# A change to a kernel

A Trainium2 kernel in raw Bass. Each change is traced through the code before it is run; then its result is given, and at the end why.

## The inputs

From the reference program:

~~~python
D_MODEL = 1024
BATCH = 1
SEQ = 512
DEPTH = 2
CONV_CH = D_MODEL // 2
CONV_WIDTH = 31
DIFF_HEADS = 4
DIFF_HEAD_DIM = (D_MODEL // 2) // DIFF_HEADS // 2
DIFF_QK = 2 * DIFF_HEADS * DIFF_HEAD_DIM
DIFF_V = DIFF_HEADS * 2 * DIFF_HEAD_DIM
ROPE_THETA = 500000.0
ROT_DIM = DIFF_HEAD_DIM // 4
GDN_HEADS = 4
GDN_HEAD_DIM = (D_MODEL // 2) // GDN_HEADS
GDN_W = GDN_HEADS * GDN_HEAD_DIM
GDN_CONV = 4
GDN_CHUNK = 64
FOX_HEADS = 4
FOX_HEAD_DIM = (D_MODEL // 2) // FOX_HEADS
FOX_W = FOX_HEADS * FOX_HEAD_DIM
Q_BLOCK = 128
D_FF = ((8 * D_MODEL + 3 * 256 - 1) // (3 * 256)) * 256
EVEN_IN = 2 * CONV_CH + 2 * DIFF_QK + DIFF_V
ODD_IN = 4 * GDN_W + 2 * GDN_HEADS + 3 * FOX_W + FOX_HEADS
MIX_W = CONV_CH + DIFF_V
kernel_name = 'hybrid_conformer_diffattn_gdn_fox'
~~~

The reference program's inputs, by name, type and shape:

~~~text
x: float32 [1, 512, 1024]
mix_norm_w: float32 [2, 1024]
ffn_norm_w: float32 [2, 1024]
final_norm_w: float32 [1024]
w_in_even: float32 [1, 1024, 2560]
conv_w: float32 [1, 31, 512]
conv_b: float32 [1, 512]
conv_ln_w: float32 [1, 512]
conv_ln_b: float32 [1, 512]
lambda_q1: float32 [1, 64]
lambda_k1: float32 [1, 64]
lambda_q2: float32 [1, 64]
lambda_k2: float32 [1, 64]
diff_subln_w: float32 [1, 128]
gdn_conv_w: float32 [1, 4, 1536]
w_in_odd: float32 [1, 1024, 3596]
gdn_a_log: float32 [1, 4]
gdn_dt_bias: float32 [1, 4]
gdn_norm_w: float32 [1, 128]
fox_forget_bias: float32 [1, 4]
w_out: float32 [2, 1024, 1024]
w_gate: float32 [2, 1024, 2816]
w_up: float32 [2, 1024, 2816]
w_down: float32 [2, 2816, 1024]
~~~

## The kernel

This version passes the check below. Parts that the changes do not touch are left out, as marked.

~~~python
import math
import numpy as np
import concourse.bass as bass
from concourse import mybir
P = 128
S = 512
D = 1024
NB = S // P
KD = D // P
FF = 2816
KF = FF // P
H = 4
TAPS, GTAPS = 31, 4
TILE = 1024
BIG = -1.0e30
T_IN0 = 0
T_OUT0 = T_IN0 + 20
T_GU0 = T_OUT0 + KD
T_DN0 = T_GU0 + 2 * KF
T_IN1 = T_DN0 + KF
T_OUT1 = T_IN1 + 29
T_GU1 = T_OUT1 + KD
# ... lines 23 to 25 left out
E_OUT0 = E_IN0 + 20
E_GU0 = E_OUT0 + KD
E_DN0 = E_GU0 + 2 * KF
E_IN1 = E_DN0 + KD
E_OUT1 = E_IN1 + 28
E_GU1 = E_OUT1 + KD
# ... lines 32 to 39 stand in the diff
V_CONVB = V_CONVW + 4 * TAPS + 4
V_LNW = V_CONVB + 4
V_LNB = V_LNW + 4
V_SUBLN = V_LNB + 4
V_GCONV = V_SUBLN + 1
V_GNORM = V_GCONV + 12 * GTAPS
# ... lines 46 to 52 stand in the diff
PAD, REP = TAPS - 1, S + 4 * TAP_STEPS - 4
LAG = 6
FILL_STEPS = 75
# ... lines 56 to 58 left out
def odd_tile(e):
    return T_IN1 + e + (1 if e >= HEAD_TILE else 0)
# ... lines 61 to 65 left out
QK_TILE_1 = T_IN0 + 5
def slot_tile(n):
    return T_IN0 + 6 + n - sum(s[0] == "c" for s in SLOTS[:n])
# ... lines 69 to 77 stand in the diff
        last = SLOTS[n - 1] if n else ("q", 1)
        after = [[], [], [], []]
        if last[0] == "q":
            after[0].append(("rope", last[1]))
        if last[0] == "g" and last[2] == 1:
            after[0].append(("gate", last[1]))
        if 3 <= n < 17:
            after[1].append(("diff_t", n - 3))
        if 2 <= n < 17:
            after[1].append(("diff_w", n - 2))
        if last[0] != "c":
            after[1].append(("lo", QK_TILE_1 + RING if not n else slot_tile(n - 1) + RING))
# ... lines 90 to 101 left out
        for part in range(4):
# ... lines 103 to 120 left out
def fox_order():
    order = [("fox_cb", 0), ("fox_s", 0), ("fox_s", 1), ("fox_m", 0), ("fox_m", 1)]
# ... lines 123 to 134 left out
def odd_order():
# ... lines 136 to 145 left out
    order = [("l2", 0), ("tok", 6)] + first + [("tok", 7)]
# ... lines 147 to 157 left out
    norm = [("norm_sq", 0), ("norm_sum", 0), ("norm_ms", 0), ("norm_root", 0), ("norm_rec", 0), ("norm_bc", 0)] + [
# ... lines 159 to 167 left out
def shape_constants():
# ... lines 169 to 180 left out
    half = 8
# ... lines 182 to 193 left out
def build(nc, x_d, w_d, vec_d, row_d, const_d, rope_d, out_d):
# ... lines 195 to 200 left out
    def at(name, shape, dt, offset):
        t = nc.alloc_sbuf_tensor_at(name, [P] + list(shape), dt, offset=offset)
        return t, offset + (int(np.prod(shape)) * size[dt] + 31) // 32 * 32
    base = 16512
    xT, p = at("xT", [KD, S], f32, base)
    raw, p = at("raw", [RAW, TILE], f32, p)
    wring, p = at("wring", [RING, 2, TILE], f32r, p)
    at_H = p
    HH, p = at("HH", [KD, 2, S], f32r, p)
    consts, p = at("consts", [5 + len(LEVELS), P], f32, p)
# ... lines 211 to 216 stand in the diff
    at_small = p
    at_A = p = (p + 2848 + 127) // 128 * 128
    AA, p = at("AA", [KF, 2, S], f32r, p)
# ... lines 220 to 227 left out
    lam, q = at("lam", [8], f32, q)
# ... lines 229 to 252 left out
    rope, q = at("rope", [2 * S + P], f32, q)
    ub1, q = at("ub1", [PAD + S + 2], f32, q)
    reps, q = at("reps", [GROUPS, REP], f32, q)
# ... lines 256 to 261 stand in the diff
    pbuf, q = at("pbuf", [2, 2, S], f32, q)
    wbuf, q = at("wbuf", [2, S], f32, q)
    ub0, q = at("ub0", [PAD + S + 2], f32, q)
    assert q <= at_A + 4 * 2 * S * 4
    ub = (ub0, ub1)
    cw, _ = at("cw", [4 * GROUPS * TAP_STEPS, 32], f32, at_A + 4 * 2 * S * 4)
# ... lines 268 to 271 left out
    oT, osq = qk[:, 0:H], qk[:, H:2 * H]
# ... lines 273 to 283 left out
    cin, _ = at("cin", [S + GTAPS - 1], f32, at_A)
    hrow, _ = at("hrow", [S], f32, at_z)
# ... lines 286 to 288 left out
    G5, _ = at("G5", [5, H, P], f32, at_work)
    gbufs = [[G8[:, n] for n in range(6)], [G8[:, 6], G8[:, 7]] + [G5[:, n] for n in range(4)]]
    St_b = G5[:, 4]
    gsq, _ = at("gsq", [H, S], f32, at_work)
    outT, _ = at("outT", [KD, S], f32, at_H)
# ... lines 294 to 299 left out
    PS = nc.alloc_psum_tensor("PS", [P, 8, S], f32)
    ident, cums, ones = consts[:, 0], consts[:, 1], consts[:, 2]
# ... lines 302 to 307 left out
    def blk(b):
        return slice(b * P, (b + 1) * P)
    def hd(ps_bank):
        return PS[:, ps_bank].rearrange("p (h c) -> p h c", h=H)
    def vcol(n):
        return vec[:, n:n + 1]
    def conv_bank(c):
        return 2 + SLOTS.index(("c", c)) % 2
    sems = {}
    def sem(name):
        if name not in sems:
            sems[name] = nc.alloc_semaphore(name)
# ... lines 320 to 333 stand in the diff
    down_done = sem("down_done")
    out_done = sem("out_done")
    dchain = sem("dve_chain")
    UNITS = [(h, i) for h in range(H) for i in range(NB)]
    FINAL = 4
    QK_BANK = [4, 5] + [2 + n % 2 for n, s in enumerate(SLOTS) if s[0] == "q"]
    QK_TILE = [T_IN0 + 4, T_IN0 + 5] + [slot_tile(n) for n, s in enumerate(SLOTS) if s[0] == "q"]
# ... lines 341 to 343 left out
    SUB_COLS = ((0, 12), (12, 16))
    FOX_T, FOX_V = 2, 3
    block = nc.Block()
# ... lines 347 to 361 stand in the diff
            sp.wait_ge(sem("gated"), c + 1)
            if c in (1, 2):
                sp.wait_ge(sem("conv_mm"), c)
            elif c == 3:
                sp.wait_ge(tile_used, T_OUT0)
            dst = reps3 if c == 3 else reps
# ... lines 368 to 378 stand in the diff
                replicate(REPLICATE_AFTER.index(t))
        with sp.Fori(UNROLLED // RING, N_TILES // RING) as r:
            for j in range(RING):
                behind = (j - RAW) % RING
                done = r if j < RAW else r + 1
                sp.wait_ge(hi_ready[behind], done)
                sp.wait_ge(lo_ready[behind], done)
                src = w_d[bass.ds(r * RING + j, 1)].rearrange("a p c -> (a p) c")
                sp.dma_start(raw[:, j % RAW], src).then_inc(raw_loaded[j % RAW], 16)
        for t in range(N_TILES // RING * RING, N_TILES):
# ... lines 389 to 399 stand in the diff
    def _(pool):
        def lo(t):
            pool.wait_ge(hi_ready[t % RING], slot_round(t))
            if t >= RING:
# ... lines 404 to 431 stand in the diff
            if e == HEAD_TILE - 1:
                lo(T_IN1 + HEAD_TILE + RING)
        pool.wait_ge(sem("gdn_scalars"), 1)
        nc.gpsimd.memset(St_b, 0.0).then_inc(sem("state_zero"), 1)
        for kind, a in odd_order():
            if kind == "evac":
                lo(odd_tile(a) + RING)
            if kind == "gdn":
# ... lines 440 to 443 left out
                    nc.gpsimd.tensor_tensor(vtok[:, i], vtok[:, i], per_head(beta[:, i]), ALU.mult).then_inc(gdn_pool[st], 1)
                if b == STEP_W:
                    pool.wait_ge(gdn_mm[st], j * PE_STEPS + STEP_W - 1)
# ... lines 447 to 483 stand in the diff
        def ffn(s, tg, eg, last):
            g0 = KF * s
            with act.Fori(0, KF // 2) as r:
                for c in range(2):
                    done = r * 2 + (g0 + c + 1)
                    act.wait_ge(evacuated, r * RING + (eg + 2 * c + 1))
                    nc.scalar.activation(gbuf[:, c], gbuf[:, c], ACT.Silu).then_inc(sem("gate_silu"), 1)
                    for u in range(2):
                        j = 2 * c + u
                        t = tg + RING + j
                        if u:
# ... lines 495 to 501 stand in the diff
            whole = KF // RING - (1 if last else 0)
# ... lines 503 to 517 stand in the diff
                act.wait_ge(sem("diff_max"), u + 1)
                if u >= 2 and m == 0:
# ... lines 520 to 522 left out
                                     accum_out=asum[:, u % 2, m:m + 1]).then_inc(sem("diff_exp"), 1)
        def wt_copy(u, sem_t, sem_c, dst, bank, sem_pv):
# ... lines 525 to 528 left out
            nc.scalar.activation(dst[:, h % 2, 0:i + 1, blk(i)],
                                 PS[:, bank, 0:(i + 1) * P].rearrange("p (j c) -> p j c", c=P),
                                 ACT.Copy).then_inc(sem(sem_c), 1)
        for kind, a in even_order():
            if kind == "qk" and a == (0, 0):
                act.wait_ge(sem("masks_loaded"), 16)
                nc.scalar.activation(mask16[:, 0], ident, ACT.Copy).then_inc(sem("mask16"), 1)
                nc.scalar.activation(mask16[:, 1], cmask, ACT.Copy).then_inc(sem("mask16"), 1)
# ... lines 537 to 540 left out
            elif kind == "v_evac":
                act.wait_ge(sem("lam_sum"), 1)
                nc.scalar.activation(lam[:, 4:6], PS[:, 6, 0:2], ACT.Exp).then_inc(sem("lam_exp"), 1)
            elif kind == "qk_evac":
                hi(QK_TILE[a] + RING)
            elif kind == "gate_evac":
                c, m = SLOTS[a][1:]
                hi(slot_tile(a) + RING)
                if m:
                    act.wait_ge(evacuated, slot_tile(a) + 1)
                    nc.scalar.activation(sqb[:, c % 2], sqb[:, c % 2], ACT.Sigmoid).then_inc(sem("gate_sig"), 1)
            elif kind == "conv_evac":
                act.wait_ge(sem("conv_mm"), a + 1)
                nc.scalar.activation(cacc[:, a], PS[:, conv_bank(a)], ACT.Identity, bias=vcol(V_CONVB + a)).then_inc(sem("conv_done"), 1)
# ... lines 555 to 558 left out
            elif kind == "diff_v":
                act.wait_ge(sem("diff_pv"), a + 1)
                nc.scalar.activation(oT[:, a], PS[:, DIFF_V], ACT.Copy)
                nc.scalar.activation(osq[:, a], PS[:, DIFF_V], ACT.Square).then_inc(sem("diff_osq"), 1)
            elif kind == "ln_centre":
                act.wait_ge(sem("ln_centred"), a + 1)
                nc.scalar.activation(lnsq[:, a], cacc[:, a], ACT.Square).then_inc(sem("ln_sq"), 1)
# ... lines 566 to 568 left out
            elif kind == "conv_silu":
                act.wait_ge(sem("ln_scaled"), a + 1)
                nc.scalar.activation(ytmp[:, a], cacc[:, a], ACT.Silu, bias=vcol(V_LNB + a),
                                     scale=vcol(V_LNW + a)).then_inc(sem("y_tmp"), 1)
                act.wait_ge(sem("y_tmp"), a + 1)
                nc.scalar.activation(AA[:, 4 + a, 0], ytmp[:, a], ACT.Copy).then_inc(sem("y_hi"), 1)
            elif kind == "sub_root":
                g = slice(*SUB_COLS[a])
                act.wait_ge(sem("stat_ms"), a + 1)
                nc.scalar.activation(ost[:, 0, g], ost[:, 0, g], ACT.Sqrt).then_inc(sem("stat_root"), 1)
            elif kind == "sub_hi":
                act.wait_ge(sem("y_scaled"), a + 1)
                nc.scalar.activation(AA[:, a, 0], oT[:, a], ACT.Copy).then_inc(sem("y_hi"), 1)
# ... lines 582 to 594 stand in the diff
        def tok_copy(m):
            act.wait_ge(sem("tok_t"), m + 1)
            nc.scalar.activation((ktok, vtok)[m // 4][:, :, m % 4], PS[:, 4 + m % 2].rearrange("p (b c) -> p b c", b=NB),
                                 ACT.Copy).then_inc(sem("tok_ready"), 1)
        for e in range(12):
            if e < HEAD_TILE:
                hi(odd_tile(e) + RING)
            if e == HEAD_TILE - 1:
                hi(T_IN1 + HEAD_TILE + RING)
            if e >= HEAD_TILE:
                hi(odd_tile(e) + RING)
# ... lines 606 to 616 left out
            nc.scalar.activation(dst, hbuf[:, e % 2], ACT.Silu).then_inc(sem("gsilu"), 1)
            if e < 8:
# ... lines 619 to 621 left out
                nc.scalar.activation(sqb[:, e % 2], dst, ACT.Square).then_inc(sem("gsq"), 1)
            if e == 6:
# ... lines 624 to 626 left out
                nc.scalar.activation(beta[:], baf[:, :, 0:4], ACT.Exp, scale=-1.0).then_inc(sem("gate_exp"), 1)
# ... lines 628 to 660 left out
        def fox_exp(u):
# ... lines 662 to 665 left out
            nc.scalar.activation(fbuf[:, u % 2, 0:n], tbuf[:, u % 2, 0:n], ACT.Exp, bias=amax[:, 0, u % 2:u % 2 + 1],
                                 scale=-1.0, accum_out=asum[:, 0, u % 2:u % 2 + 1]).then_inc(sem("fox_exp"), 1)
        for kind, a in odd_order():
# ... lines 669 to 677 left out
            elif kind == "z_silu":
                act.wait_ge(evacuated, E_IN1 + 24 + a + 1)
# ... lines 680 to 684 left out
            elif kind == "fox_v":
                act.wait_ge(sem("fox_pv"), a + 1)
                nc.scalar.activation(AA[:, a, 0], PS[:, FOX_V], ACT.Copy).then_inc(sem("fox_hi"), 1)
            elif kind == "norm_sq":
# ... lines 689 to 691 left out
                for h in range(H):
                    nc.scalar.activation(gsq[:, h], qT[:, h], ACT.Square).then_inc(sem("gdn_osq"), 1)
# ... lines 694 to 696 left out
            elif kind == "norm_hi":
                act.wait_ge(sem("gy_ready"), a + 1)
                nc.scalar.activation(AA[:, 4 + a, 0], qT[:, a], ACT.Copy).then_inc(sem("y_hi"), 1)
# ... lines 700 to 712 stand in the diff
        V = nc.vector
        seq = [0]
        def link(ins):
# ... lines 716 to 733 stand in the diff
        def residual(n, e, bank):
            V.tensor_tensor(xT[:, n], xT[:, n], PS[:, bank], ALU.add).then_inc(evacuated, 1)
            dve.wait_ge(evacuated, e + 1)
        def ffn(s, tg, eg, last):
            with dve.Fori(0, KF // 2) as r:
                for c in range(2):
                    cnt = r * 2 + (KF * s + c + 1)
                    for u, buf in enumerate((gbuf, ubuf)):
                        dve.wait_ge(tile_used, r * RING + (tg + 2 * c + u + 1))
                        V.tensor_tensor(buf[:, c], PS[:, 2 * c + u], rstd[:], ALU.mult).then_inc(evacuated, 1)
                    dve.wait_ge(evacuated, r * RING + (eg + 2 * c + 2))
                    for u in range(2):
# ... lines 746 to 750 left out
                        dve.wait_ge(hi_ready[t % RING], r + slot_round(t))
                        V.tensor_tensor(wring[:, t % RING, 1], raw[:, t % RAW], wring[:, t % RING, 0].bitcast(f32),
                                        ALU.subtract).then_inc(lo_ready[t % RING], 1)
                        if u == 0:
                            dve.wait_ge(sem("ffn_hi"), cnt)
                            V.tensor_tensor(AA[:, bass.ds(r * 2 + c, 1), 1].rearrange("p a b -> p (a b)"), ubuf[:, c],
                                            AA[:, bass.ds(r * 2 + c, 1), 0].rearrange("p a b -> p (a b)").bitcast(f32),
                                            ALU.subtract).then_inc(sem("ffn_lo"), 1)
            td = tg + 2 * KF
            whole = KF // RING - (1 if last else 0)
            with dve.Fori(0, whole) as r:
                for j in range(RING):
                    t = td + RING + j
                    dve.wait_ge(hi_ready[t % RING], r + slot_round(t))
                    V.tensor_tensor(wring[:, t % RING, 1], raw[:, t % RAW], wring[:, t % RING, 0].bitcast(f32),
                                    ALU.subtract).then_inc(lo_ready[t % RING], 1)
            for t in range(td + RING + whole * RING, td + KF + (0 if last else RING - LATE)):
# ... lines 768 to 774 stand in the diff
                if n < KD - 1:
                    dve.wait_ge(down_done, (s // 2 - 1) * (KD - 1) + n + 1)
# ... lines 777 to 809 stand in the diff
            dve.wait_ge(rope_loaded, 16)
            dve.wait_ge(sem("rope_mm"), j + 1)
            dst = qk[:, j // 2 + 4 * (j % 2)]
            V.tensor_tensor(dst, hbuf[:, j % 2], rope[:, 0:S], ALU.mult)
            V.tensor_tensor(sqb[:, j % 2], PS[:, QK_BANK[j]], rope[:, S:2 * S], ALU.mult).then_inc(sem("rope_sin"), 1)
            dve.wait_ge(sem("rope_sin"), j + 1)
            V.tensor_tensor(dst, dst, sqb[:, j % 2], ALU.add).then_inc(sem("qk_ready"), 1)
        def diff_max(u):
            n = (u % NB + 1) * P
            dve.wait_ge(sem("diff_s"), u + 1)
            bank = 4 + 2 * (u % 2)
            V.tensor_reduce(amax[:, u % 2], PS[:, bank:bank + 2, 0:n], AX.X, ALU.max, negate=True).then_inc(sem("diff_max"), 1)
        def diff_combine(u):
            n = (u % NB + 1) * P
            dve.wait_ge(sem("diff_exp"), 2 * u + 2)
# ... lines 825 to 829 left out
            V.scalar_tensor_tensor(wbuf[:, u % 2, 0:n], pbuf[:, u % 2, 1, 0:n], arec[:, u % 2, 1:2],
                                   pbuf[:, u % 2, 0, 0:n], ALU.mult, ALU.add).then_inc(sem("diff_w"), 1)
        def y_lo(k, chunk, src):
            dve.wait_ge(sem("y_hi"), k)
            V.tensor_tensor(AA[:, chunk, 1], src, AA[:, chunk, 0].bitcast(f32), ALU.subtract).then_inc(y_ready, 1)
# ... lines 835 to 840 left out
        for kind, a in even_order():
# ... lines 842 to 847 left out
            elif kind == "v_evac":
# ... lines 849 to 851 left out
                dve.wait_ge(tile_used, 4)
                for b in range(NB):
                    V.tensor_scalar(vtk[:, b], PS[:, b], rtok[:, b:b + 1], None, ALU.mult).then_inc(evacuated, 1)
# ... lines 855 to 947 left out
        dve.wait_ge(sem("cin_zero"), 1)
        for e in range(12):
            bank = e % 4
# ... lines 951 to 958 left out
            for k in range(1, GTAPS):
                ins = V.scalar_tensor_tensor(hbuf[:, e % 2], cin[:, k:k + S], vcol(V_GCONV + GTAPS * e + k), hbuf[:, e % 2],
# ... lines 961 to 976 left out
        def gdn(i, k):
# ... lines 978 to 983 left out
            def product(step):
                dve.wait_ge(gdn_mm[st], j * PE_STEPS + step + 1)
# ... lines 986 to 1044 left out
        def rest(kind, a):
# ... lines 1046 to 1053 left out
            elif kind == "fox_v":
                dve.wait_ge(sem("fox_hi"), a + 1)
                V.tensor_tensor(AA[:, a, 1], PS[:, FOX_V], AA[:, a, 0].bitcast(f32), ALU.subtract).then_inc(sem("fox_y"), 1)
            elif kind == "norm_ms":
                dve.wait_ge(sem("stat_mm"), 3)
                V.tensor_scalar(ost[:, 0], PS[:, 4, 0:16], 1.0 / P, 1e-6, ALU.mult, ALU.add).then_inc(sem("stat_ms"), 1)
# ... lines 1060 to 1069 left out
        for kind, a in odd_order():
# ... lines 1071 to 1076 left out
            elif kind == "l2":
                dve.wait_ge(sem("l2_mm"), 8)
                V.tensor_scalar(l2s[:].rearrange("p a b -> p (a b)"), PS[:, 7, 0:32], 1e-6, None, ALU.add).then_inc(sem("l2_ms"), 1)
# ... lines 1080 to 1086 left out
            else:
                rest(kind, a)
        out_proj(3, T_OUT1, E_OUT1)
# ... lines 1090 to 1098 stand in the diff
            return nc.tensor.matmul(out, lhsT, rhs, start=start, stop=stop)
        def product(out, w, x, start, stop):
            mm(out, w[0], x[0], start, False)
            mm(out, w[0], x[1], False, False)
            return mm(out, w[1], x[0], False, stop)
        def wpair(slot, cols):
            return wring[:, slot, 0, cols], wring[:, slot, 1, cols]
        def arrived(t):
            pe.wait_ge(hi_ready[t % RING], slot_round(t))
            pe.wait_ge(lo_ready[t % RING], slot_round(t))
        def stationary(t, e, src, feed=None):
            arrived(t)
            if e >= 4:
                pe.wait_ge(evacuated, e - 3)
            for k in range(KD):
                if feed is not None:
                    pe.wait_ge(h_ready, feed + k + 1)
                last = product(PS[:, e % 4], wpair(t % RING, blk(k)), (src[:, k, 0], src[:, k, 1]), k == 0, k == KD - 1)
            last.then_inc(tile_used, 1)
        def moving(t0, j, e0):
            arrived(t0 + j)
            for m in range(2):
                k = 2 * j + m
                w = wpair((t0 + j) % RING, slice(m * S, (m + 1) * S))
                for b in range(NB):
                    if k == 0:
                        pe.wait_ge(evacuated, e0 + b - 3)
                    last = product(PS[:, (e0 + b) % 4], (HH[:, k, 0, blk(b)], HH[:, k, 1, blk(b)]), w, k == 0, k == KD - 1)
            last.then_inc(tile_used, 1)
# ... lines 1128 to 1131 left out
        def norm_stats(s, bank):
            pe.wait_ge(ssq_done, 7 * (s + 1))
            for b in range(NB):
                last = token_sum(PS[:, bank, b:b + 1], ssq[:, blk(b)])
            last.then_inc(norm_sum, 1)
        def norm_spread(s, bank):
            pe.wait_ge(norm_tok, s + 1)
            for b in range(NB):
                last = spread(PS[:, bank, blk(b)], rtok[:, b:b + 1])
            last.then_inc(norm_bc, 1)
        def diff_scores(u):
# ... lines 1143 to 1145 left out
                pe.wait_ge(sem("diff_exp"), 2 * (u - 1))
            for m in range(2):
                bank = 4 + 2 * (u % 2) + m
                part = slice(64 * m, 64 * m + 64)
                mm(PS[:, bank, 0:n], qk[part, h, blk(i)], qk[part, 4 + h, 0:n], True, False)
            for m in range(2):
                bank = 4 + 2 * (u % 2) + m
# ... lines 1153 to 1163 left out
        def bank_free(n):
            if n < 2:
                pe.wait_ge(evacuated, 4)
                return
            before = SLOTS[n - 2]
            if before[0] == "g":
                pe.wait_ge(evacuated, slot_tile(n - 2) + 1)
# ... lines 1171 to 1174 left out
        def tile_part(t, bank, part):
            for k in (2 * part, 2 * part + 1):
                last = product(PS[:, bank], wpair(t % RING, blk(k)), (HH[:, k, 0], HH[:, k, 1]), k == 0, k == KD - 1)
            if part == 3:
# ... lines 1179 to 1198 stand in the diff
                    arrived(QK_TILE[j])
                    if j >= 2:
                        bank_free(SLOTS.index(("q", j)))
                tile_part(QK_TILE[j], QK_BANK[j], part)
            elif kind == "val_gate":
                n, part = a
                if part == 0:
                    arrived(slot_tile(n))
                    bank_free(n)
                tile_part(slot_tile(n), 2 + n % 2, part)
            elif kind == "conv":
                c, part = a
# ... lines 1211 to 1221 left out
            elif kind == "rope":
                pe.wait_ge(rope_loaded, 16)
                pe.wait_ge(evacuated, QK_TILE[a] + 1)
                mm(PS[:, QK_BANK[a]], rope[:, 2 * S:], hbuf[:, a % 2]).then_inc(sem("rope_mm"), 1)
# ... lines 1226 to 1262 left out
                pe.wait_ge(sem("diff_exp"), 30 + 2 * a)
# ... lines 1264 to 1297 left out
        def out_proj(t0, e0, slots, ready):
            def part(n, some):
# ... lines 1300 to 1316 left out
        def ffn(s, tg, eg, norm):
# ... lines 1318 to 1323 left out
            with pe.Fori(1, KF // 2) as r:
                for j in range(RING):
                    t = tg + j
                    slot = t % RING
                    pe.wait_ge(hi_ready[slot], r + slot_round(t))
                    pe.wait_ge(lo_ready[slot], r + slot_round(t))
                    pe.wait_ge(evacuated, r * RING + (eg + j - 3))
                    for k in range(KD):
                        last = product(PS[:, j], wpair(slot, blk(k)), (HH[:, k, 0], HH[:, k, 1]), k == 0, k == KD - 1)
                    last.then_inc(tile_used, 1)
            td = tg + 2 * KF
            pe.wait_ge(evacuated, eg + 2 * KF)
            for k in range(RING):
# ... lines 1337 to 1340 left out
                last.then_inc(tile_used, 1)
            with pe.Fori(1, KF // RING) as r:
                for j in range(RING):
                    t = td + j
                    pe.wait_ge(hi_ready[t % RING], r + slot_round(t))
                    pe.wait_ge(lo_ready[t % RING], r + slot_round(t))
# ... lines 1347 to 1350 left out
                    last.then_inc(tile_used, 1)
# ... lines 1352 to 1355 left out
            for n in range(KD):
                for k in rest:
                    last = product(PS[:, n], wpair((td + k) % RING, blk(n)), (AA[:, k, 0], AA[:, k, 1]), False, k == KF - 1)
                    if n == KD - 1:
                        last.then_inc(tile_used, 1)
# ... lines 1361 to 1363 left out
        def tok_transpose(m):
            pe.wait_ge(sem("gsilu"), m + 5)
            if m >= 2:
                pe.wait_ge(sem("tok_ready"), m - 1)
            src = kT[:, m] if m < H else sqb[:, m % 2]
# ... lines 1369 to 1379 stand in the diff
                for k in range(KD):
                    last = product(PS[:, 6], wpair((T_IN1 + HEAD_TILE) % RING, blk(k)), (HH[:, k, 0], HH[:, k, 1]), k == 0, k == KD - 1)
                last.then_inc(tile_used, 1)
            if e == HEAD_TILE + 1:
                pe.wait_ge(small_loaded, 16)
                pe.wait_ge(sem("head_rows"), 1)
                mm(PS[:, 6, 64:76], ones[0:1, :], rowv[0:1, :])
# ... lines 1387 to 1492 left out
        for kind, a in odd_order():
# ... lines 1494 to 1594 left out
~~~

## The check

Each version is built for the chip and then run in the instruction-level simulator with its race detector on. The run must end, and the outputs must be finite and agree with the reference within bounds. A version can fail by a data race, a semaphore race, a deadlock, NaN or inf, wrong values, a read of memory that it has not written, or a refusal by the build. The simulator fills memory that was never written with NaN and refuses most reads of bytes that still belong to an earlier tile.

## Change 1, to the kernel above

~~~diff
--- before.py
+++ after.py
@@ -32,8 +32,8 @@
 E_DN1 = E_GU1 + 2 * KF
 HEAD_TILE = 4
 RING = 4
-HI_AFTER = (1, 3, 5, 7)
 RAW = 2
+FIRST = 4
 LATE = KF % RING
 V_NORM = 0
 V_CONVW = 40
@@ -46,7 +46,6 @@
 V_LAM = V_GNORM + 1
 V_STACK = V_LAM + 4
 N_VEC = V_STACK + 32
-OUT_DVE = 5
 GROUPS, SHIFTS, TAP_STEPS = 4, 4, 8
 REPLICATE_AFTER = (13, 19, 23, 25)
 UNROLLED = 28
@@ -69,9 +68,9 @@
 def even_order():
     order = []
     for j in range(4):
-        order += [("cw", j), ("norm", 0), ("v", j)] if j == 3 else [("v", j), ("cw", j)]
-    order.append(("v_evac", 0))
-    order += [("qk", (0, part)) for part in range(4)] + [("qk_evac", 0)]
+        order += [("v", j), ("cw", j)]
+    order += [("norm", 0), ("qk", (0, 0)), ("norm_bc", 0), ("v_evac", 0)]
+    order += [("qk", (0, part)) for part in range(1, 4)] + [("qk_evac", 0)]
     order += [("qk", (1, 0)), ("qk", (1, 1)), ("rope", 0), ("qk", (1, 2)), ("qk", (1, 3)), ("qk_evac", 1)]
     for n, slot in enumerate(SLOTS):
         kind = slot[0]
@@ -211,6 +210,7 @@
     at_work = p
     hbuf, p = at("hbuf", [2, S], f32, p)
     sqb, p = at("sqb", [2, S], f32, p)
+    squares, _ = at("squares", [4, S], f32, at_work)
     ssq, p = at("ssq", [S], f32, p)
     rstd, p = at("rstd", [S], f32, p)
     vec, p = at("vec", [N_VEC], f32, p)
@@ -256,6 +256,7 @@
     cacc, q = at("cacc", [4, S], f32, q)
     qk, q = at("qk", [8, S], f32, q)
     vtk, q = at("vtk", [NB, S], f32, q)
+    first_raw, _ = at("first_raw", [FIRST - RAW, TILE], f32, q)
     WT, q = at("WT", [2, NB, S], f32, q)
     assert q <= TOP, (q, TOP)
     q = at_A
@@ -320,14 +321,22 @@
         return sems[name]
     def slot_round(t):
         return t // RING + 1
-    x_loaded = [sem(f"x_loaded{n}") for n in range(4)]
+    def raw_count(t):
+        return 16 * (t // RAW + 1 if t < RAW else t // RAW)
+    def raw_tile(t):
+        return first_raw[:, t - RAW] if RAW <= t < FIRST else raw[:, t % RAW]
+    def raw_before(t):
+        return t - FIRST if t < FIRST + RAW else t - RAW
+    x_loaded = [sem(f"x_loaded{n}") for n in range(5)]
+    X_PART = (0, 1, 2, 2, 3, 3, 4, 4)
+    first_loaded = [sem(f"first_loaded{n}") for n in range(FIRST - RAW)]
     gdn_mm, gdn_act, gdn_dve, gdn_pool = [[sem(f"gdn{n}_{e}") for n in range(2)] for e in ("products", "act", "dve", "pool")]
     const_loaded, vec_loaded, rope_loaded, small_loaded = map(sem, ("const_loaded", "vec_loaded", "rope_loaded", "small_loaded"))
     raw_loaded = [sem(f"raw_loaded{n}") for n in range(RAW)]
     hi_ready = [sem(f"hi_ready{n}") for n in range(RING)]
     lo_ready = [sem(f"lo_ready{n}") for n in range(RING)]
     tile_used, evacuated = sem("tile_used"), sem("evacuated")
-    feed_mul, feed_hi, feed_sq, ssq_done, h_ready = map(sem, ("feed_mul", "feed_hi", "feed_sq", "ssq_done", "h_ready"))
+    feed_hi, feed_sq, ssq_done, h_ready = map(sem, ("feed_hi", "feed_sq", "ssq_done", "h_ready"))
     norm_sum, norm_ms, norm_sqrt, norm_tok, norm_bc, norm_rstd = map(
         sem, ("norm_sum", "norm_ms", "norm_sqrt", "norm_tok", "norm_bc", "norm_rstd"))
     y_ready = sem("y_ready")
@@ -347,15 +356,19 @@
     block.__enter__()
     @block.sync
     def _(sp):
-        def load_x(n):
-            sp.dma_start(xT[:, 2 * n:2 * n + 2], x_d[:, 2 * n:2 * n + 2]).then_inc(x_loaded[n], 16)
+        def load_x(part):
+            n0, n1 = X_PART.index(part), KD - X_PART[::-1].index(part)
+            sp.dma_start(xT[:, n0:n1], x_d[:, n0:n1]).then_inc(x_loaded[part], 16)
         sp.dma_start(vec[:], vec_d).then_inc(vec_loaded, 16)
         load_x(0)
         sp.dma_start(raw[:, 0], w_d[0]).then_inc(raw_loaded[0], 16)
         load_x(1)
+        load_x(2)
         sp.dma_start(raw[:, 1], w_d[1]).then_inc(raw_loaded[1], 16)
-        for n in range(2, 4):
-            load_x(n)
+        load_x(3)
+        sp.dma_start(first_raw[:, 0], w_d[2]).then_inc(first_loaded[0], 16)
+        load_x(4)
+        sp.dma_start(first_raw[:, 1], w_d[3]).then_inc(first_loaded[1], 16)
         sp.dma_start(consts[:, 0:3].rearrange("p a b -> p (a b)"), const_d[:, 0:3 * P]).then_inc(const_loaded, 16)
         sp.dma_start(rowv[0:1, :], row_d).then_inc(small_loaded, 16)
         def replicate(c):
@@ -368,11 +381,11 @@
             for sh in range(SHIFTS):
                 for g in range(GROUPS):
                     sp.dma_start(dst[32 * sh:32 * sh + 32, g], ub[c % 2][32 * g:32 * g + 32, sh:sh + REP]).then_inc(sem(f"replicated{c}"), 16)
-        for t in range(RAW, UNROLLED):
-            sp.wait_ge(hi_ready[(t - RAW) % RING], slot_round(t - RAW))
-            sp.wait_ge(lo_ready[(t - RAW) % RING], slot_round(t - RAW))
+        for t in range(FIRST, UNROLLED):
+            sp.wait_ge(hi_ready[raw_before(t) % RING], slot_round(raw_before(t)))
+            sp.wait_ge(lo_ready[raw_before(t) % RING], slot_round(raw_before(t)))
             sp.dma_start(raw[:, t % RAW], w_d[t]).then_inc(raw_loaded[t % RAW], 16)
-            if t == RING - 1:
+            if t == FIRST + RAW - 1:
                 sp.dma_start(rope[:], rope_d).then_inc(rope_loaded, 16)
                 sp.dma_start(consts[:, 3:].rearrange("p a b -> p (a b)"), const_d[:, 3 * P:]).then_inc(sem("masks_loaded"), 16)
             if t in REPLICATE_AFTER:
@@ -389,11 +402,8 @@
             sp.wait_ge(hi_ready[(t - RAW) % RING], slot_round(t - RAW))
             sp.wait_ge(lo_ready[(t - RAW) % RING], slot_round(t - RAW))
             sp.dma_start(raw[:, t % RAW], w_d[t]).then_inc(raw_loaded[t % RAW], 16)
-        for n in (0, 1, 5, 2, 3, 6, 4, 7):
-            if n < OUT_DVE:
-                sp.wait_ge(sem("out_ready"), n + 1)
-            else:
-                sp.wait_ge(sem("out_ready_pool"), n - OUT_DVE + 1)
+        for n in range(KD):
+            sp.wait_ge(sem("out_ready"), n + 1)
             sp.dma_start(out_d[:, n], outT[:, n]).then_inc(out_done, 16)
         sp.wait_ge(out_done, 16 * KD)
     @block.gpsimd
@@ -404,28 +414,9 @@
                 pool.wait_ge(tile_used, t - RING + 1)
             nc.gpsimd.tensor_tensor(wring[:, t % RING, 1], raw[:, t % RAW], wring[:, t % RING, 0].bitcast(f32),
                                     ALU.subtract).then_inc(lo_ready[t % RING], 1)
-        def add_squares(s, n):
-            if n == 0:
-                return
-            pool.wait_ge(feed_sq, KD * s + n + 1)
-            if n == 1:
-                if s:
-                    pool.wait_ge(norm_sum, s)
-                nc.gpsimd.tensor_tensor(ssq[:], sqb[:, 0], sqb[:, 1], ALU.add).then_inc(ssq_done, 1)
-            else:
-                pool.wait_ge(ssq_done, 7 * s + n - 1)
-                nc.gpsimd.tensor_tensor(ssq[:], ssq[:], sqb[:, n % 2], ALU.add).then_inc(ssq_done, 1)
-        for n in range(KD):
-            add_squares(0, n)
         for u in ub:
             nc.gpsimd.memset(u[:, 0:PAD], 0.0).then_inc(sem("pad_zero"), 1)
             nc.gpsimd.memset(u[:, PAD + S:], 0.0).then_inc(sem("pad_zero"), 1)
-        for n in range(KD):
-            if n < 4:
-                lo(T_OUT0 + RING + n)
-            add_squares(1, n)
-        for n in range(KD):
-            add_squares(2, n)
         nc.gpsimd.memset(cin[:, 0:GTAPS - 1], 0.0).then_inc(sem("cin_zero"), 1)
         for e in range(12):
             lo(odd_tile(e) + RING)
@@ -447,37 +438,29 @@
                     nc.gpsimd.tensor_tensor(gbufs[st][3], ktok[:, i], per_head(kscal[:, 1, i]), ALU.mult).then_inc(gdn_pool[st], 1)
                     pool.wait_ge(gdn_pool[st], j * POOL_STEPS + 2)
                     nc.gpsimd.tensor_tensor(ktok[:, i], ktok[:, i], per_head(kscal[:, 2, i]), ALU.mult).then_inc(gdn_pool[st], 1)
-        for n in range(KD):
-            if n < 4:
-                lo(T_OUT1 + RING + n)
-            add_squares(3, n)
-        for n in range(KD):
-            add_squares(4, n)
-        for n in range(OUT_DVE, KD):
-            pool.wait_ge(evacuated, E_DN1 + n + 1)
-            nc.gpsimd.tensor_scalar(outT[:, n], xT[:, n], vcol(V_NORM + KD * FINAL + n), None, ALU.mult).then_inc(sem("out_weighted"), 1)
-        pool.wait_ge(sem("out_weighted"), KD - OUT_DVE)
-        pool.wait_ge(norm_rstd, FINAL + 1)
-        for n in range(OUT_DVE, KD):
-            nc.gpsimd.tensor_tensor(outT[:, n], outT[:, n], rstd[:], ALU.mult).then_inc(sem("out_ready_pool"), 1)
     @block.scalar
     def _(act):
         def hi(t):
-            act.wait_ge(raw_loaded[t % RAW], 16 * (t // RAW + 1))
+            if RAW <= t < FIRST:
+                act.wait_ge(first_loaded[t - RAW], 16)
+            else:
+                act.wait_ge(raw_loaded[t % RAW], raw_count(t))
             if t >= RING:
                 act.wait_ge(tile_used, t - RING + 1)
-            nc.scalar.activation(wring[:, t % RING, 0], raw[:, t % RAW], ACT.Copy).then_inc(hi_ready[t % RING], 1)
-        def feed(s, n):
-            if s < FINAL:
-                act.wait_ge(feed_mul, KD * s + n + 1)
-                nc.scalar.activation(HH[:, n, 0], hbuf[:, n % 2], ACT.Copy).then_inc(feed_hi, 1)
-            else:
-                act.wait_ge(evacuated, E_DN1 + n + 1)
-            if n >= 2:
-                act.wait_ge(ssq_done, 7 * s + max(n - 2, 1))
+            nc.scalar.activation(wring[:, t % RING, 0], raw_tile(t), ACT.Copy).then_inc(hi_ready[t % RING], 1)
+        def feed_hi_(s, n):
+            nc.scalar.activation(HH[:, n, 0], xT[:, n], ACT.Copy, scale=vcol(V_NORM + KD * s + n)).then_inc(feed_hi, 1)
+        def feed_square(s, n):
+            if n >= 4:
+                act.wait_ge(ssq_done, 7 * s + max(n - 4, 1))
             elif s:
                 act.wait_ge(ssq_done, 7 * s)
-            nc.scalar.activation(sqb[:, n % 2], xT[:, n], ACT.Square).then_inc(feed_sq, 1)
+            nc.scalar.activation(squares[:, n % 4], xT[:, n], ACT.Square).then_inc(feed_sq, 1)
+        def feed(s, n, e0):
+            act.wait_ge(evacuated, e0 + n + 1)
+            if s < FINAL:
+                feed_hi_(s, n)
+            feed_square(s, n)
         def norm_root(s):
             act.wait_ge(norm_ms, s + 1)
             nc.scalar.activation(nst[:], nst[:], ACT.Sqrt).then_inc(norm_sqrt, 1)
@@ -495,7 +478,7 @@
                             act.wait_ge(sem("ffn_mul"), done)
                             nc.scalar.activation(AA[:, bass.ds(r * 2 + c, 1), 0].rearrange("p a b -> p (a b)"),
                                                  ubuf[:, c], ACT.Copy).then_inc(sem("ffn_hi"), 1)
-                        act.wait_ge(raw_loaded[t % RAW], r * (16 * RING // RAW) + 16 * (t // RAW + 1))
+                        act.wait_ge(raw_loaded[t % RAW], r * (16 * RING // RAW) + raw_count(t))
                         act.wait_ge(tile_used, r * RING + (t - RING + 1))
                         nc.scalar.activation(wring[:, t % RING, 0], raw[:, t % RAW], ACT.Copy).then_inc(hi_ready[t % RING], 1)
             td = tg + 2 * KF
@@ -503,15 +486,24 @@
             with act.Fori(0, whole) as r:
                 for j in range(RING):
                     t = td + RING + j
-                    act.wait_ge(raw_loaded[t % RAW], r * (16 * RING // RAW) + 16 * (t // RAW + 1))
+                    act.wait_ge(raw_loaded[t % RAW], r * (16 * RING // RAW) + raw_count(t))
                     act.wait_ge(tile_used, r * RING + (t - RING + 1))
                     nc.scalar.activation(wring[:, t % RING, 0], raw[:, t % RAW], ACT.Copy).then_inc(hi_ready[t % RING], 1)
             for t in range(td + RING + whole * RING, td + KF + (0 if last else RING - LATE)):
                 hi(t)
+        act.wait_ge(vec_loaded, 16)
         for n in range(KD):
-            feed(0, n)
-            if n in HI_AFTER:
-                hi(HI_AFTER.index(n))
+            act.wait_ge(x_loaded[X_PART[n]], 16)
+            feed_hi_(0, n)
+            if n < 2:
+                act.wait_ge(raw_loaded[0], 16)
+                ins = nc.scalar.activation(wring[:, 0, 0, n * S:(n + 1) * S], raw[:, 0, n * S:(n + 1) * S], ACT.Copy)
+                ins.then_inc(hi_ready[0] if n else sem("first_hi"), 1)
+            elif n % 2 == 0:
+                hi(n // 2)
+            if n % 2:
+                feed_square(0, n - 1)
+                feed_square(0, n)
         def diff_exp(u):
             n = (u % NB + 1) * P
             for m in range(2):
@@ -582,13 +574,13 @@
         for n in range(KD):
             if n < 4:
                 hi(T_OUT0 + RING + n)
-            feed(1, n)
+            feed(1, n, E_OUT0)
             if n >= 4:
                 hi(T_OUT0 + RING + n)
         norm_root(1)
         ffn(0, T_GU0, E_GU0, False)
         for n in range(KD):
-            feed(2, n)
+            feed(2, n, E_DN0)
         for t in range(T_IN1 + RING - LATE, T_IN1 + RING):
             hi(t)
         norm_root(2)
@@ -700,13 +692,13 @@
         for n in range(KD):
             if n < 4:
                 hi(T_OUT1 + RING + n)
-            feed(3, n)
+            feed(3, n, E_OUT1)
             if n >= 4:
                 hi(T_OUT1 + RING + n)
         norm_root(3)
         ffn(1, T_GU1, E_GU1, True)
         for n in range(KD):
-            feed(4, n)
+            feed(4, n, E_DN1)
         norm_root(4)
     @block.vector
     def _(dve):
@@ -716,18 +708,28 @@
             seq[0] += 1
             ins.then_inc(dchain, 1)
             dve.wait_ge(dchain, seq[0])
-        def feed_mul_(s, n):
-            if n >= 2:
-                dve.wait_ge(h_ready, KD * s + n - 1)
-            V.tensor_scalar(hbuf[:, n % 2], xT[:, n], vcol(V_NORM + KD * s + n), None, ALU.mult).then_inc(feed_mul, 1)
         def feed_lo(s, n):
             dve.wait_ge(feed_hi, KD * s + n + 1)
-            V.tensor_tensor(HH[:, n, 1], hbuf[:, n % 2], HH[:, n, 0].bitcast(f32), ALU.subtract).then_inc(h_ready, 1)
-        def norm_finish(s, bank):
+            V.scalar_tensor_tensor(HH[:, n, 1], xT[:, n], vcol(V_NORM + KD * s + n), HH[:, n, 0].bitcast(f32),
+                                   ALU.mult, ALU.subtract).then_inc(h_ready, 1)
+        def add_square(s, n):
+            if n == 0:
+                return
+            dve.wait_ge(feed_sq, KD * s + n + 1)
+            if n == 1:
+                if s:
+                    dve.wait_ge(norm_sum, s)
+                V.tensor_tensor(ssq[:], squares[:, 0], squares[:, 1], ALU.add).then_inc(ssq_done, 1)
+            else:
+                dve.wait_ge(ssq_done, 7 * s + n - 1)
+                V.tensor_tensor(ssq[:], ssq[:], squares[:, n % 4], ALU.add).then_inc(ssq_done, 1)
+        def norm_rstd_tokens(s, bank):
             dve.wait_ge(norm_sum, s + 1)
             V.tensor_scalar(nst[:], PS[:, bank, 0:NB], 1.0 / D, 1e-6, ALU.mult, ALU.add).then_inc(norm_ms, 1)
             dve.wait_ge(norm_sqrt, s + 1)
             V.reciprocal(rtok[:], nst[:]).then_inc(norm_tok, 1)
+        def norm_finish(s, bank):
+            norm_rstd_tokens(s, bank)
             dve.wait_ge(norm_bc, s + 1)
             V.tensor_copy(rstd[:], PS[:, bank]).then_inc(norm_rstd, 1)
             dve.wait_ge(norm_rstd, s + 1)
@@ -768,7 +770,7 @@
                 lo(t)
         def lo(t):
             dve.wait_ge(hi_ready[t % RING], slot_round(t))
-            V.tensor_tensor(wring[:, t % RING, 1], raw[:, t % RAW], wring[:, t % RING, 0].bitcast(f32),
+            V.tensor_tensor(wring[:, t % RING, 1], raw_tile(t), wring[:, t % RING, 0].bitcast(f32),
                             ALU.subtract).then_inc(lo_ready[t % RING], 1)
         def down(s, td, e0):
             for n in range(KD):
@@ -777,33 +779,38 @@
                 else:
                     dve.wait_ge(tile_used, td + KF)
                 residual(n, e0 + n, n)
-                if s < FINAL:
-                    feed_mul_(s, n)
-                    if n:
+                if n:
+                    if s < FINAL:
                         feed_lo(s, n - 1)
+                    add_square(s, n - 1)
             if s < FINAL:
                 feed_lo(s, KD - 1)
+                add_square(s, KD - 1)
         def out_proj(s, t0, e0):
             for n in range(KD):
                 dve.wait_ge(tile_used, t0 + n + 1)
                 residual(n, e0 + n, (e0 + n) % 4)
-                feed_mul_(s, n)
                 if n:
                     feed_lo(s, n - 1)
-                if n >= 5:
+                    add_square(s, n - 1)
                     lo(t0 + RING + n - 1)
             feed_lo(s, KD - 1)
+            add_square(s, KD - 1)
             lo(t0 + RING + KD - 1)
         dve.wait_ge(vec_loaded, 16)
         for n in range(KD):
-            dve.wait_ge(x_loaded[n // 2], 16)
-            feed_mul_(0, n)
-            if n:
-                feed_lo(0, n - 1)
-            if n in (2, 4, 6):
-                lo(n // 2 - 1)
-        feed_lo(0, KD - 1)
-        lo(RING - 1)
+            dve.wait_ge(x_loaded[X_PART[n]], 16)
+            feed_lo(0, n)
+            if n < 2:
+                dve.wait_ge(hi_ready[0] if n else sem("first_hi"), 1)
+                half = slice(n * S, (n + 1) * S)
+                V.tensor_tensor(wring[:, 0, 1, half], raw[:, 0, half], wring[:, 0, 0, half].bitcast(f32),
+                                ALU.subtract).then_inc(lo_ready[0] if n else sem("first_lo"), 1)
+            elif n % 2 == 0:
+                lo(n // 2)
+            if n % 2:
+                add_square(0, n - 1)
+                add_square(0, n)
         V.tensor_tensor(lam[0:64, 0:1], vec[0:64, V_LAM:V_LAM + 1], vec[0:64, V_LAM + 1:V_LAM + 2], ALU.mult).then_inc(sem("lam_prod"), 1)
         V.tensor_tensor(lam[0:64, 1:2], vec[0:64, V_LAM + 2:V_LAM + 3], vec[0:64, V_LAM + 3:V_LAM + 4], ALU.mult).then_inc(sem("lam_prod"), 1)
         def rope_finish(j):
@@ -1090,9 +1097,10 @@
         norm_finish(3, 7)
         ffn(1, T_GU1, E_GU1, True)
         down(4, T_DN1, E_DN1)
-        norm_finish(4, 7)
-        for n in range(OUT_DVE):
-            V.scalar_tensor_tensor(outT[:, n], xT[:, n], vcol(V_NORM + KD * FINAL + n), rstd[:], ALU.mult, ALU.mult).then_inc(sem("out_ready"), 1)
+        norm_rstd_tokens(4, 7)
+        dve.wait_ge(norm_bc, FINAL + 1)
+        for n in range(KD):
+            V.scalar_tensor_tensor(outT[:, n], xT[:, n], vcol(V_NORM + KD * FINAL + n), PS[:, 7], ALU.mult, ALU.mult).then_inc(sem("out_ready"), 1)
     @block.tensor
     def _(pe):
         def mm(out, lhsT, rhs, start=True, stop=True):
@@ -1179,20 +1187,26 @@
                 last.then_inc(tile_used, 1)
         for kind, a in even_order():
             if kind == "v":
-                if a == 3:
-                    pe.wait_ge(const_loaded, 16)
-                    norm_stats(0, 7)
-                arrived(T_IN0 + a)
+                if a == 0:
+                    pe.wait_ge(sem("first_hi"), 1)
+                    pe.wait_ge(sem("first_lo"), 1)
+                else:
+                    arrived(T_IN0 + a)
                 for k in (2 * a, 2 * a + 1):
+                    if k == 1:
+                        arrived(T_IN0)
                     w = wpair((T_IN0 + a) % RING, slice(k % 2 * S, (k % 2 + 1) * S))
                     pe.wait_ge(h_ready, k + 1)
                     for b in range(NB):
                         last = product(PS[:, b], (HH[:, k, 0, blk(b)], HH[:, k, 1, blk(b)]), w, k == 0, k == KD - 1)
                 last.then_inc(tile_used, 1)
-                if a == 3:
-                    norm_spread(0, 7)
-                    pe.wait_ge(sem("lam_prod"), 2)
-                    mm(PS[:, 6, 0:2], ones[0:64, :], lam[0:64, 0:2]).then_inc(sem("lam_sum"), 1)
+            elif kind == "norm":
+                pe.wait_ge(const_loaded, 16)
+                norm_stats(0, 7)
+            elif kind == "norm_bc":
+                norm_spread(0, 7)
+                pe.wait_ge(sem("lam_prod"), 2)
+                mm(PS[:, 6, 0:2], ones[0:64, :], lam[0:64, 0:2]).then_inc(sem("lam_sum"), 1)
             elif kind == "qk":
                 j, part = a
                 if part == 0:
@@ -1369,11 +1383,24 @@
             for b in range(NB):
                 last = nc.tensor.transpose(PS[:, 4 + m % 2, blk(b)], src[:, blk(b)], ident)
             last.then_inc(sem("tok_t"), 1)
+        for pair in ((0, 1), (2, 3)):
+            for k in range(4):
+                for e in pair:
+                    if k == 0:
+                        arrived(T_IN1 + e)
+                        pe.wait_ge(evacuated, E_DN0 + e + 1)
+                    pe.wait_ge(h_ready, 2 * KD + k + 1)
+                    product(PS[:, e], wpair((T_IN1 + e) % RING, blk(k)), (HH[:, k, 0], HH[:, k, 1]), k == 0, False)
         for e in range(12):
-            stationary(odd_tile(e), E_IN1 + e, HH, feed=2 * KD if e == 0 else None)
+            if e < 4:
+                for k in range(4, KD):
+                    pe.wait_ge(h_ready, 2 * KD + k + 1)
+                    last = product(PS[:, e], wpair((T_IN1 + e) % RING, blk(k)), (HH[:, k, 0], HH[:, k, 1]), False, k == KD - 1)
+                last.then_inc(tile_used, 1)
+            else:
+                stationary(odd_tile(e), E_IN1 + e, HH)
             if e == 0:
                 norm_stats(2, 7)
-            if e == 1:
                 norm_spread(2, 7)
             if e == HEAD_TILE - 1:
                 arrived(T_IN1 + HEAD_TILE)
~~~

### Trace

1. The hunks, in diff order.
- Constants: `HI_AFTER` and `OUT_DVE` go, `FIRST = 4` comes.
- `even_order`: order of v, cw, norm, norm_bc, v_evac.
- Buffers: `squares` [4, S] at `at_work`, over `hbuf` and `sqb`; `first_raw` [2, TILE] at the start of `WT`.
- Helpers: `raw_count`, `raw_tile`, `raw_before`, five `x_loaded`, two `first_loaded`; `feed_mul` goes.
- SP: x in five parts, tiles 2 and 3 into `first_raw`, the unrolled loop starts at 4, and all outputs wait on `out_ready`.
- Pool: `add_squares`, the `lo` calls for T_OUT0 and T_OUT1, and the final weighting all go.
- ACT: `feed_hi_` scales xT straight into HH; squares take four slots; tile 0 is split in halves; `feed` gains `e0`.
- DVE: `feed_lo` becomes a fused op; `add_square` moves here; `lo` covers all out_proj tiles; the final output reads PS bank 7.
- PE: tile 0 starts on a half; norm is split; the first four odd tiles are interleaved over k 0..3.

2. Raw counts. Tiles 0 and 1 need 16. Tile 4 is the second load into raw[0], and `16 * (4 // 2)` = 32; tile 5 is also 32, and tile 6 is 48, the third load. SP before tile 4 waits on tile 0, before tile 5 on tile 1, before tile 6 on tile 4 (slot 0, round 2). The dynamic loop starts at r = 7 with tile 28 and waits slot 2 to reach 7, which is tile 26. The counts agree.

3. Tile 0 halves. ACT increments `first_hi` at n = 0 and `hi_ready[0]` at n = 1; DVE does the same with `first_lo` and `lo_ready[0]`. PE waits for both first halves, and at k = 1 calls `arrived(T_IN0)`. Each half is written before PE reads it.

4. `first_raw` is 2 * 1024 * 4 = 8192 bytes; `WT` is 2 * 4 * 512 * 4 = 16384 bytes, and `assert q <= TOP` after it covers both. Could the transposed weights land in it while tile 2 or 3 is still read? DVE's `lo` of these tiles waits for ACT's `hi_ready` and precedes the `diff_max` that the diff_exp chain needs. No conflict shows there.

5. Square slots. ACT at n = 4 waits `ssq_done` >= 7s + 1, set by the add that reads slots 0 and 1. At n = 5 the wait is again 1, and slot 1 is read in the same add. At n = 7 the wait is 3, which is the add of square 3. For s > 0 and n < 4 the wait is 7s. DVE adds square n-1 after residual n, so ACT's wait for an older add cannot form a cycle. At n = 1, DVE waits `norm_sum` >= s before overwriting ssq. The four slots hold.

6. Operands. The ACT Copy takes a [P, 1] scale; the Trainium skill allows per-partition pointer scales on ACTIVATE. `vec_loaded` and `x_loaded[X_PART[n]]` precede the reads. X_PART gives parts 0:1, 1:2, 2:4, 4:6, 6:8, all eight chunks. The final `scalar_tensor_tensor` has one PSUM tensor input, PS[:, 7], and one SBUF tensor; the limit of one PSUM tensor input is kept, and `norm_bc` >= 5 orders the read after PE's spread.

7. out_proj. At loop n DVE runs `lo(t0 + RING + n - 1)` for n = 1..7, and the last after the loop, so all eight tiles are covered. ACT runs `hi` of offset n before feed(n) for n < 4 and after it for n >= 4; DVE's `lo` for offset n-1 needs feed(n-1), whose `evacuated` is already given. Nothing waits in a circle.

8. The Pool queue after the removals. What stands between the pads and cin? The printed context is now contiguous:
`nc.gpsimd.memset(u[:, PAD + S:], 0.0)` and then `nc.gpsimd.memset(cin[:, 0:GTAPS - 1], 0.0).then_inc(sem("cin_zero"), 1)`.
Removed with the blocks are the waits `feed_sq` for s = 0, 1 and 2 (the last at 8 * 2 + 8 = 24), `ssq_done`, `norm_sum`, and the `lo` waits on `hi_ready` and `tile_used`. The `feed_sq` wait of 24 held this memset until norm 2, after the first FFN's last residual. Now no wait precedes it, so it runs near time zero.

9. Which bytes? `cin` is allocated at `at_A`: bytes 0..11 of each partition are cin[0:3]. `AA` also starts at `at_A`. So does `pbuf`: `q = at_A` is the line before `pbuf, q = at("pbuf", [2, 2, S], f32, q)`. The three columns are therefore pbuf[:, 0, 0, 0:3] and AA[:, 0, 0, 0:3].

10. Does anything order the memset with ACT's use of pbuf? The `diff_exp` of u = 0, m = 0 produces the attention exponentials that `diff_combine` reads from pbuf[:, 0, 0, 0:n]. The wait printed there is `diff_max`, which comes from DVE and PE. `cin_zero` is waited on in the printed code only by DVE, just before the odd loop. `pad_zero` is incremented by earlier Pool instructions, so a wait on it does not cover the cin memset. Pool's next increments are `lo_ready` for tiles of the odd layer, far later. Some ACT lines inside diff_exp are left out, but the removed ordering was on the Pool side, and cin_zero was formerly given only after the FFN, so no diff-stage wait on it could have existed. The memset and the ACT write are unordered.

11. AA in the same bytes: even-layer chunk 0 is written by `nc.scalar.activation(AA[:, a, 0], oT[:, a], ACT.Copy)`, and the FFN writes chunk 0 again at r = 0, c = 0. Neither is ordered with the memset. If the memset does finish early, these writes replace the zeros, and DVE's `dve.wait_ge(sem("cin_zero"), 1)` passes at once. On a chip the convolution taps of `cin[:, k:k + S]` would then read stale activations in the three pad columns: finite but wrong values. That is the second face of the same fault.

12. The odd start on PE. The pairs (0, 1) and (2, 3) wait `evacuated` >= E_DN0 + e + 1, freeing banks 0..3, and each accumulates in its own bank. `norm_stats(2, 7)` now follows work that needs tiles T_IN1 + 2 and + 3. ACT converts them before `norm_root(2)`. DVE's matching `lo` calls stand in lines left out, so its order against `norm_finish` is not settled here.

13. Ranking. The earliest conflict is the unguarded Pool memset of `cin` against ACT's write of `pbuf`, with no semaphore between them on any schedule. The lost zero padding would matter only in the odd layer, later. The race detector is expected to report the data race first.

Verdict before the run: it fails with a data race (chance of passing: 4 in 100).

### Result

The version failed with a data race.

~~~text
RaceCondition: Single-core race (core 0)
WRITE(pbuf_96) without proper synchronization with prior op WRITE(cin_111) which is Pool instruction #9, but this WRITE is only synchronized with Pool instructions through #4.
Prior Instruction I-352 :  PL Memset out=[dt.float32@cin_111_set:[[515, 128], [1, 3]]] mode=Const constant=0  update:S[cin_zero]++1
Current Instruction I-536 : ACT Activation wait:S[diff_max]>=1 out=[dt.float32@pbuf_96_set:[[2048, 128], [1, 128]], dt.float32@asum_69_set:[[4, 128], [1, 1]]] in=[dt.float32@PS_set+2048:[[4096, 128], [1, 128]], dt.float32@amax_68_set:[[4, 128], [1, 1]], 1, 0] func=ActivationFunctionType.Exp  update:S[diff_exp]++1
~~~

## Trying a fix

Steps 8 to 10 found it: the Memset I-352 of `cin_111`, Pool instruction #9, is unordered with ACT's I-536 write of `pbuf_96`, synchronized only through #4. Pool needs the lost `feed_sq` bound, 3 * KD = 24, before `cin`; that also covers the AA reuse of step 11.

~~~diff
--- before.py
+++ after.py
@@ -418,4 +418,5 @@
             nc.gpsimd.memset(u[:, 0:PAD], 0.0).then_inc(sem("pad_zero"), 1)
             nc.gpsimd.memset(u[:, PAD + S:], 0.0).then_inc(sem("pad_zero"), 1)
+        pool.wait_ge(feed_sq, 3 * KD)
         nc.gpsimd.memset(cin[:, 0:GTAPS - 1], 0.0).then_inc(sem("cin_zero"), 1)
         for e in range(12):
~~~

ACT gives the 24th `feed_sq` after `evacuated` reaches E_DN0 + 8, hence after the attention and the first FFN are finished with these bytes. DVE waits for `cin_zero` only after `down`, so no cycle forms, and the later increments follow on the same ACT queue. The remaining risk is a second fault hidden behind this race, in the new odd start on PE, the reuse of `squares` or the left-out lines; passing is likely. Chance of passing: 85 in 100.

The patched version deadlocked.

~~~text
DeadlockException: Deadlock detected!
simulate(): machine quiescent with 48 timeline(s) still parked — deadlock:
  core 0 I-1558: parked on SemWait { wait: SyncWait { sync_type: semaphore, id: 136, ant_name: Some("norm_ms"), wait_mode: sem_ge_imm, wait_value: Some(5), wait_reg: None }, receive_overhead_ns: 8 }
  core 0 I-3062: parked on SemWait { wait: SyncWait { sync_type: semaphore, id: 135, ant_name: Some("norm_sum"), wait_mode: sem_ge_imm, wait_value: Some(5), wait_reg: None }, receive_overhead_ns: 7 }
  core 0 I-3064: parked on DeviceAcquire { device: Engine { engine: DVE, component: WAIT_STAGE }, role: OTHER, parts: DeviceParts { mask: 65535, mode: 0 } }
  core 0 I-3066: parked on DeviceAcquire { device: Engine { engine: DVE, component: WAIT_STAGE }, role: OTHER, parts: DeviceParts { mask: 65535, mode: 0 } }
[cut]
~~~

### A second try, on top of the first

The first race is gone; it hid this fault. I-3062 waits for `norm_sum` >= 5 and I-1558 for `norm_ms` >= 5, so norm 4 never starts; the message is cut after I-3066. `norm_stats(4, 7)` likely stands behind PE's wait for `ssq_done` >= 7 * 5 = 35. Norms 0 to 3 give 28. In `down(4, T_DN1, E_DN1)` the loop adds squares only up to 6, six increments, which makes 34. The change placed the last `add_square(s, KD - 1)` under `if s < FINAL:`, false for s = FINAL = 4, so square 7 is never added. PE, DVE and ACT then wait along the chain. The repair has to add the last square for every s. `out_proj` already does so, and lowering PE's count would lose a square.

~~~diff
--- before.py
+++ after.py
@@ -787,5 +787,5 @@
             if s < FINAL:
                 feed_lo(s, KD - 1)
-                add_square(s, KD - 1)
+            add_square(s, KD - 1)
         def out_proj(s, t0, e0):
             for n in range(KD):
~~~

Norm 4 now gives seven `ssq_done`, 35 in all. The added call waits for `feed_sq` >= 40, which ACT gives after `evacuated` reaches E_DN1 + 8, already incremented by the last residual, so no cycle arises. For s = 2 nothing changes. The remaining risk is the output stage, run here for the first time, with its read of PS bank 7 and `outT` over HH; `norm_bc` >= 5 orders the bank, and passing is likely. Chance of passing: 92 in 100.

The patched version passed the check.

The patched version passed: the message of the second run is gone with the seventh add, and both hunks together pass; it was not run on a chip. The patch cures both faults. It gives up only the early start of the `cin` memset and keeps the move of the squares to DVE. The place of the final `norm_stats` call in left-out lines was a guess, marked as likely; the pass fits it.

## Why change 1 failed

The deciding rule comes from the first message: two writes to the same bytes from different engines need an order, which here only a chain of semaphore waits can give. Before the change, the last `feed_sq` wait of `add_squares(2, n)` on Pool held the memset back until the even layer and the first FFN had finished with those bytes.

The second fault falls under the rule of a wait for at least a count: it ends only if the code gives that many increments. Before the change Pool ran `add_squares(4, n)` for all n, with no condition on `FINAL`.

A chip would likely be harmed (not run): an early memset is overwritten by `pbuf` and `AA` data, `cin_zero` already stands, and the odd convolution reads that data as padding. The missing last add would also leave the final norm waiting.

The trace in hindsight. Steps 8 to 10 decided it and hold: the removed waits, the shared address, and no order with the Exp.

There is one omission. Steps 1, 5 and 7 never test `down` in the pass with s = `FINAL`, where the last `add_square` was skipped. Step 13 does not rank this hang, which the second run showed once the race was cured. On step 7: for offsets 0 to 3 ACT's `hi` comes before the feed of the same n, so the `hi_ready` wait of DVE's `lo` there does not need that feed, but `lo` stands behind `feed_lo`, which waits for it; the conclusion of step 7 stands. Step 12 left a DVE order open on left-out lines; the patches leave that code unchanged, and the patched version passed.

To carry over. When work moves off an engine, list the waits that go with it and check whether the next instruction left there writes bytes shared with another buffer. Where the moved work sits under a last-pass condition, recount its semaphore for that pass.
